# A change to a kernel

A Trainium2 kernel in raw Bass. Each change is traced through the code before it is run; then its result is given, and at the end why.

## The inputs

From the reference program:

~~~python
D_MODEL = 1024
BATCH = 1
SEQ = 256
DEPTH = 1
HEAD_DIM = 64
N_HEADS_MOBA = D_MODEL // HEAD_DIM // 2
N_HEADS_SWA = D_MODEL // HEAD_DIM // 2
N_KV_SWA = 2
N_HEADS = N_HEADS_MOBA + N_HEADS_SWA
D_MOBA = N_HEADS_MOBA * HEAD_DIM
D_SWA_Q = N_HEADS_SWA * HEAD_DIM
D_SWA_KV = N_KV_SWA * HEAD_DIM
D_MIX = D_MOBA + D_SWA_Q
D_IN = 3 * D_MOBA + D_SWA_Q + 2 * D_SWA_KV
MOBA_BLOCK = 256
MOBA_TOPK = 3
MOBA_QCHUNK = 32
SWA_WINDOW = 128
SWA_BLOCK = 128
REL_BUCKETS = 32
REL_MAX_DIST = 1024
N_EXPERTS = 32
TOP_K = 4
D_FF = 1024
SWIGLU_LIMIT = 7.0
SWIGLU_ALPHA = 1.702
EPS = 1e-5
NEG = -1e30
kernel_name = "hymba_moba_swa_sink_moe_adaln"
_drawn_inputs = setup_inputs
def setup_inputs(seed: int = 0) -> dict:
    key = jax.random.key(seed)
    ks = jax.random.split(key, 20)
    f32 = jnp.float32
    def nrm(k, shape, s):
        return jax.random.normal(k, shape, f32) * s
    return {
        "x": nrm(ks[0], (BATCH, SEQ, D_MODEL), 1.0),
        "c": nrm(ks[1], (BATCH, D_MODEL), 1.0),
        "g_attn": 1.0 + nrm(ks[2], (DEPTH, D_MODEL), 0.02),
        "w_ada": nrm(ks[3], (DEPTH, D_MODEL, 6 * D_MODEL), 0.5 * D_MODEL ** -0.5),
        "b_ada": nrm(ks[4], (DEPTH, 6 * D_MODEL), 0.02),
        "w_in": nrm(ks[5], (DEPTH, D_MODEL, D_IN), D_MODEL ** -0.5),
        "b_in": nrm(ks[6], (DEPTH, D_IN), 0.02),
        "w_out": nrm(ks[7], (DEPTH, D_MIX, D_MODEL), D_MIX ** -0.5),
        "b_out": nrm(ks[8], (DEPTH, D_MODEL), 0.02),
        "rel_table": nrm(ks[9], (REL_BUCKETS, N_HEADS), 0.5),
        "sinks": nrm(ks[10], (DEPTH, N_HEADS_SWA), 1.0),
        "g_ffn": 1.0 + nrm(ks[11], (DEPTH, D_MODEL), 0.02),
        "w_router": nrm(ks[12], (DEPTH, D_MODEL, N_EXPERTS), D_MODEL ** -0.5),
        "b_router": nrm(ks[13], (DEPTH, N_EXPERTS), 0.01),
        "w_gate_up": nrm(ks[14], (DEPTH, N_EXPERTS, D_MODEL, 2 * D_FF), D_MODEL ** -0.5),
        "b_gate_up": nrm(ks[15], (DEPTH, N_EXPERTS, 2 * D_FF), 0.02),
        "w_down": nrm(ks[16], (DEPTH, N_EXPERTS, D_FF, D_MODEL), D_FF ** -0.5),
        "b_down": nrm(ks[17], (DEPTH, N_EXPERTS, D_MODEL), 0.02),
        "g_final": 1.0 + nrm(ks[18], (D_MODEL,), 0.02),
    }
def setup_inputs(seed=0):
    import zlib
    import numpy as np
    out = dict(_drawn_inputs(seed))
    spreads = {}
    factors = {'g_attn': 7.695,
     'b_in': 6.587,
     'b_out': 5.025,
     'sinks': 23.02,
     'g_ffn': 3.731,
     'b_router': 5.731,
     'b_gate_up': 8.0,
     'b_down': 42.863,
     'g_final': 8.498}
    for name, (base, spread) in spreads.items():
        noise = np.random.default_rng([zlib.crc32(name.encode()), seed]).standard_normal(out[name].shape)
        drawn = base * np.exp(spread * noise) if base else spread * noise
        out[name] = __import__('jax').numpy.asarray(drawn.astype(out[name].dtype))
    for name, factor in factors.items():
        out[name] = (out[name] * factor).astype(out[name].dtype)
    return out
~~~

## The kernel

This version passes the check below. Parts that the changes do not touch are left out, as marked.

~~~python
from contextlib import ExitStack
import math
import concourse.bass as bass
from concourse import mybir
import numpy as np
P = 128
D = 1024
S = 256
TT = S // P
KT = D // P
DH = 64
NH = 16
NHM = 8
D_IN = 2304
NE = 32
TOPK = 4
FF = 1024
# ... lines 18 to 25 left out
SLOTS = 64
PB = 4
ROUNDS = S // SLOTS
RING = 8
CW = 512
EPB = 4
CPE = 6
ITERS = NE // EPB
HB = 4
QW = CW // 2
# ... lines 36 to 38 left out
ACT = mybir.ActivationFunctionType
AX = mybir.AxisListType
SHIFT_A, SCALE_A, GATE_A, SHIFT_F, SCALE_F, GATE_F = range(6)
# ... lines 42 to 50 stand in the diff
    exact = BUCKETS // 2
    for m in range(384):
        d = 255 - m
# ... lines 54 to 64 left out
def mask_rows():
    rows = np.zeros((2, NH), np.float32)
# ... lines 67 to 69 left out
def build(nc, x, vectors, w_ada, b_ada_row, w_in, b_in_row, w_out, b_out, rel_table,
          sinks, w_router, b_router, w_gate_up, b_gate_up, w_down, b_down, g_final, bucket_hot, masks,
          toeplitz, out):
    with ExitStack() as ctx:
        def sb(name, shape, dt=F32):
            return ctx.enter_context(nc.sbuf_tensor(name, shape, dt))
        def sem(name):
            return ctx.enter_context(nc.semaphore(name))
        bank = [ctx.enter_context(nc.psum_tensor(f"bank{i}", [P, 512], F32)) for i in range(8)]
        ring = sb("ring", [P, RING, KT, CW])
        x_rows = sb("x_rows", [P, TT, D])
        xn_rows = sb("xn_rows", [P, TT, D])
        hT = sb("hT", [P, KT, S])
        gates = sb("gates", [P, 2, D])
        ident = sb("ident", [P, P])
        ones = sb("ones", [P, P])
        earlier = sb("earlier", [P, P])
# ... lines 87 to 89 left out
        c_sb, ga_sb, gf_sb = col[:, 0:8], col[:, 8:16], col[:, 16:24]
        ba_sb, bi_sb = col[:, 24:72], col[:, 72:90]
        sc_sb = col[:, 90:98]
        nbq_sb = col[:, 98:106]
        mul_a, add_a = col[:, 106:114], col[:, 114:122]
        mul_f, add_f = col[:, 122:130], col[:, 130:138]
        stat = sb("stat", [P, 16])
        eps = stat[:, 14:15]
# ... lines 98 to 104 left out
        sinkexp = sb("sinkexp", [P, NHM, TT])
        peak = sb("peak", [1, 2], I32)
        prob = sb("prob", [P, PB, 384])
# ... lines 108 to 114 stand in the diff
        bias = late[:, 0:4096].rearrange("p (h n) -> p h n", h=NH)
        qT = late[:, 4096:6144].rearrange("p (b n) -> p b n", b=8)
        kT = late[:, 6144:7424].rearrange("p (b n) -> p b n", b=5)
        v_rows = late[:, 7424:8704].rearrange("p (t n) -> p t n", t=TT)
# ... lines 119 to 122 left out
        xT_e = piece(2 * KT * 2 * SLOTS).rearrange("p (b k n) -> p b k n", b=2, k=KT)
# ... lines 124 to 127 left out
        is_expert = piece(2 * SLOTS).rearrange("p (b n) -> p b n", b=2)
# ... lines 129 to 140 left out
        bgu = hT[:, :, :].rearrange("p k n -> p (k n)")
        chunk_in = [sem(f"chunk_in{i}") for i in range(RING)]
        chunk_used = sem("chunk_used")
        x_in, vec_in, same_in, hot_in = sem("x_in"), sem("vec_in"), sem("same_in"), sem("hot_in")
        line_out, bias_in, b_out_in = sem("line_out"), sem("bias_in"), sem("b_out_in")
        b_out_gated, b_out_added, pads = sem("b_out_gated"), sem("b_out_added"), sem("pads")
# ... lines 147 to 152 stand in the diff
        xn_ready, x_turned, hT_dve, hT_act = sem("xn_ready"), sem("x_turned"), sem("hT_dve"), sem("hT_act")
        mod_ready, ada_rows, ada_taken = sem("mod_ready"), sem("ada_rows"), sem("ada_taken")
        proj, proj_act, proj_dve = sem("proj"), sem("proj_act"), sem("proj_dve")
        scores, lows, exps, probs_ready = sem("scores"), sem("lows"), sem("exps"), sem("probs_ready")
        p_turned, pT_ready, o_ready, o_taken = sem("p_turned"), sem("pT_ready"), sem("o_ready"), sem("o_taken")
        mixed, x1_ready, xn1_ready, x1_turned = sem("mixed"), sem("x1_ready"), sem("xn1_ready"), sem("x1_turned")
        h2_dve, h2_act, logits_ready, top_ready = sem("h2_dve"), sem("h2_act"), sem("logits_ready"), sem("top_ready")
        top_exp, chosen_ready, places = sem("top_exp"), sem("chosen_ready"), sem("places")
        comb_ready, comb_turned, combT_ready = sem("comb_ready"), sem("comb_turned"), sem("combT_ready")
        routed = sem("routed")
        bdown_in, bgu_in = sem("bdown_in"), sem("bgu_in")
        picks, gathered, xT_ready = sem("picks"), sem("gathered"), sem("xT_ready")
        gate_cut, is_ready = sem("gate_cut"), sem("is_ready")
        sig_ready, act_ready = sem("sig_ready"), sem("act_ready")
        dve_e = sem("dve_e")
        act_turned, actT_ready, y_ready = sem("act_turned"), sem("actT_ready"), sem("y_ready")
        g_turned, gT_ready, scattered = sem("g_turned"), sem("gT_ready"), sem("scattered")
        moe_done, x2_ready, fin_ready = sem("moe_done"), sem("x2_ready"), sem("fin_ready")
        block = ctx.enter_context(nc.Block())
        G, U, T, Y = bank[4], bank[5], bank[6], bank[7]
        def wait_chunk(eng, n, it=None):
            landed = 16 * (n // RING + 1)
            eng.wait_ge(chunk_in[n % RING], landed if it is None else it * (16 * EPB * CPE // RING) + landed)
# ... lines 176 to 182 stand in the diff
        def job_signal(job):
            return (chunk_used if job % 2 else proj), 1
        def wait_job(eng, job):
            if job % 2:
                eng.wait_ge(chunk_used, JOB_CHUNK[job // 2] + 1)
            else:
                eng.wait_ge(proj, job // 2 + 1)
        def wait_experts(eng, it, e, chunks):
            eng.wait_ge(chunk_used, it * (EPB * CPE) + (PRE + CPE * e + chunks))
# ... lines 192 to 204 left out
        def _(sp):
# ... lines 206 to 222 left out
            def load_experts(it, p):
                for e in range(EPB):
                    for j in range(CPE):
# ... lines 226 to 231 left out
                        sp.dma_start(ring[:, n % RING], src.rearrange("a (k p) n -> p (a k) n", p=P)
                                     ).then_inc(chunk_in[n % RING], 16)
            all_rounds(sp, load_experts)
            for t in range(TT):
                sp.wait_ge(fin_ready, t + 1)
                sp.dma_start(out[t * P:(t + 1) * P, :], xn_rows[:, t, :]).then_inc(result_out, 16)
# ... lines 238 to 244 stand in the diff
            pool.affine_select(out=ident[:, :], in_=ones[:, :], compare_op=ALU.is_equal, fill=0.0,
                               base=0, pattern=[[-1, P]], channel_multiplier=1).then_inc(consts, 1)
            pool.affine_select(out=earlier[:, :], in_=ones[:, :], compare_op=ALU.is_gt, fill=0.0,
# ... lines 248 to 251 left out
            pool.dma_start(xn_rows[:, 0, :], b_out.partition_broadcast(P)).then_inc(b_out_in, 16)
            pool.wait_ge(b_out_in, 16)
            pool.wait_ge(ada_taken, 2)
            pool.tensor_tensor(xn_rows[:, 0, :], xn_rows[:, 0, :], gates[:, 0, :], ALU.mult).then_inc(b_out_gated, 1)
            pool.wait_ge(b_out_gated, 1)
            for t in range(TT):
# ... lines 258 to 280 stand in the diff
            pool.memset(slot_of[:, :, ROUNDS * NE:], -1.0).then_inc(pads, 1)
# ... lines 282 to 287 stand in the diff
        def _(a):
            a.dma_start(table_sb[0:BUCKETS, :], rel_table).then_inc(hot_in, 16)
            a.dma_start(table_sb[BUCKETS:BUCKETS + 2, :], masks).then_inc(hot_in, 16)
            a.dma_start(hot_sb, bucket_hot).then_inc(hot_in, 16)
            a.wait_ge(x_in, 16 * TT)
            for t in range(TT):
                a.activation(xn_rows[:, t, :], x_rows[:, t, :], ACT.Square,
                             accum_out=stat[:, t:t + 1]).then_inc(squares, 1)
# ... lines 296 to 310 left out
            for dst, src in ((sink_sb[:, :], sinks.partition_broadcast(P)),
                             (br_sb[:, :], b_router.partition_broadcast(P)),
                             (wr_sb[:, :, :], w_router.rearrange("(k p) n -> p k n", p=P))):
                a.dma_start(dst, src).then_inc(wr_in, 16)
            a.wait_ge(mod_ready, 1)
            for k in range(KT):
                if k % 4 == 0:
# ... lines 318 to 336 stand in the diff
                             scale=-1.0, accum_out=rowsum[:, h, 1:2])
                if h >= NHM:
                    sink = head_of(h) - NHM
# ... lines 340 to 342 left out
            def take_pT(h):
                a.wait_ge(p_turned, h + 1)
                if h >= 2:
# ... lines 346 to 354 stand in the diff
                a.activation(stat[:, 15:16], eps, ACT.Sqrt)
                for n, (half, t) in enumerate(order):
# ... lines 357 to 359 left out
                    a.activation(xg, x2, ACT.Square,
                                 accum_out=stat[:, 4 + 2 * t + half:5 + 2 * t + half]).then_inc(squares, 1)
# ... lines 362 to 365 left out
                    else:
                        a.wait_ge(first_half, before + t - TT + 1)
                        a.activation(stat[:, 10 + t:11 + t], stat[:, 5 + 2 * t:6 + 2 * t], ACT.Sqrt,
                                     bias=stat[:, 8 + t:9 + t], scale=1.0 / D).then_inc(roots, 1)
            rms_rows(x1_ready, X1_ORDER, 1, TT)
# ... lines 371 to 376 stand in the diff
                last.then_inc(h2_act, 1)
            for t in range(TT):
# ... lines 379 to 381 left out
            a.dma_start(bgu[0:NE, :], b_gate_up).then_inc(bgu_in, 16)
            a.wait_ge(comb_turned, 1)
            a.activation(combT, U[0:NE, 0:S], ACT.Copy).then_inc(combT_ready, 1)
            def experts(it, p):
                for e in range(EPB):
                    u, odd = divmod(e, 2)
# ... lines 388 to 404 left out
        def _(v):
            own = [0]
            def link(ins):
                own[0] += 1
                ins.then_inc(dve, 1)
                v.wait_ge(dve, own[0])
# ... lines 411 to 416 left out
            v.tensor_tensor(sc_sb, c_sb, sc_sb, ALU.mult).then_inc(sc_ready, 1)
            v.tensor_scalar(nbq_sb[:, 0:4], bi_sb[:, 0:4], -DH ** -0.5, None, ALU.mult)
            v.tensor_scalar(nbq_sb[:, 4:8], bi_sb[:, 12:16], -DH ** -0.5, None, ALU.mult)
            def ada_chunk(i):
# ... lines 421 to 427 stand in the diff
                link(v.tensor_scalar(acc, w[:, 0, :], sc_sb[:, 0:1], None, ALU.mult))
                for k in range(1, KT - 1):
                    link(v.scalar_tensor_tensor(acc, w[:, k, :], sc_sb[:, k:k + 1], acc, ALU.mult, ALU.add))
                v.scalar_tensor_tensor(acc, w[:, KT - 1, :], sc_sb[:, KT - 1:KT], acc, ALU.mult, ALU.add
                                       ).then_inc(ada_rows, 1)
# ... lines 433 to 435 left out
            v.wait_ge(chunk_used, 4)
            link(v.tensor_tensor(mul_a, bank[4][:, 0:8], ba_sb[:, SCALE_A * KT:(SCALE_A + 1) * KT], ALU.add))
            v.tensor_tensor(add_a, bank[4][:, 8:16], ba_sb[:, SHIFT_A * KT:(SHIFT_A + 1) * KT], ALU.add)
            v.scalar_tensor_tensor(mul_a, mul_a, 1.0, ga_sb, ALU.add, ALU.mult).then_inc(mod_ready, 1)
            v.wait_ge(mod_ready, 1)
            for k in range(KT):
                if k % 4 == 0:
# ... lines 443 to 461 stand in the diff
            ada_chunk(4)
            ada_chunk(5)
            take_gate(4)
            take_v(4)
# ... lines 466 to 472 stand in the diff
                    v.wait_ge(p_turned, h - PB + 1)
                hh = head_of(h)
# ... lines 475 to 480 left out
            def normalise(h):
# ... lines 482 to 484 left out
                link(v.reciprocal(rowsum[:, h, :], rowsum[:, h, :]))
                v.tensor_scalar(prob[:, h % PB, 0:256], prob[:, h % PB, 0:256], rowsum[:, h, 1:2], None, ALU.mult)
                v.tensor_scalar(prob[:, h % PB, 256:384], prob[:, h % PB, 256:384], rowsum[:, h, 0:1], None, ALU.mult
# ... lines 488 to 494 stand in the diff
            link(v.tensor_scalar(nsink_sb[:, :], sink_sb[:, :], -1.0, None, ALU.mult))
            for h in range(NH + 4):
                if h < NH:
                    logits(h)
                if 1 <= h <= NH:
# ... lines 500 to 505 stand in the diff
                    v.wait_ge(mixed, half + 1)
# ... lines 507 to 532 stand in the diff
                    last = v.tensor_scalar(hT[:, k, t * P:(t + 1) * P], turned[t][0][:, k * P:(k + 1) * P],
                                           mul_f[:, k:k + 1], add_f[:, k:k + 1], ALU.mult, ALU.add)
                last.then_inc(h2_dve, 1)
            v.wait_ge(pads, 3)
            for t in range(TT):
# ... lines 538 to 540 left out
                v.tensor_scalar(top_stat[:, t, 0:1], top8[:, t, 0:1], -1.0, None, ALU.mult).then_inc(top_ready, 1)
# ... lines 542 to 546 left out
            first = slot_of[:, :, 0:NE]
# ... lines 548 to 556 left out
            def weigh_tokens(first):
                for t in range(TT):
                    for i, at in ((0, first), (1, first + 1), (2, first)):
# ... lines 560 to 570 stand in the diff
            def experts(it, p):
                for e in range(EPB):
                    u, odd = divmod(e, 2)
                    before = it * (2 * EPB) + 2 * e
                    mark_expert((e + 1) % 2, p * EPB + (e + 1))
                    if odd:
                        v.wait_ge(g_turned, it * 2 + (u + 1))
                        pick_tokens(it * EPB + (e + 1))
                        weigh_tokens(it * EPB + (e + 1))
                    wait_experts(v, it, e, 2)
                    v.tensor_scalar(gate, G[:, :], LIMIT, None, ALU.min).then_inc(gate_cut, 1)
# ... lines 582 to 594 stand in the diff
                link(v.tensor_tensor(combine[:, t, :], combine[:, t, :], chosen[:, t, :], ALU.mult))
                link(v.tensor_reduce(top_stat[:, t, 1:2], combine[:, t, :], AX.X, ALU.add))
# ... lines 597 to 604 left out
            weigh_tokens(0)
            v.tensor_reduce(peak[0:1, 0:1], bank[3][0:1, 0:NE], AX.X, ALU.max)
# ... lines 607 to 614 stand in the diff
            for half, t in X2_ORDER:
                v.wait_ge(moe_done, t + 1)
# ... lines 617 to 619 left out
                v.tensor_tensor(x2, x2, xg, ALU.add).then_inc(x2_ready, 1)
# ... lines 621 to 626 left out
        def _(pe):
# ... lines 628 to 639 left out
            job = 0
            summed = 0
            def free_bank(job):
                if job >= 4:
                    before = job - 4
                    if before in (4, 5):
                        pe.wait_ge(proj_dve, before - 3)
                    else:
                        pe.wait_ge(proj_act, before + 1 if before < 4 else before - 1)
            def columns(n, blocks, job):
                for b0 in range(0, len(blocks), 2):
# ... lines 651 to 656 stand in the diff
                    job += 1
# ... lines 658 to 672 stand in the diff
                        last = pe.matmul(bank[4][:, at + m:at + m + 1], acc[:, m * P:(m + 1) * P],
                                         ones[:, 0:1], start=True, stop=True)
                    last.then_inc(chunk_used, 1)
            for i in range(4):
                ada_total(i)
# ... lines 678 to 684 stand in the diff
                    n += 1
                    continue
# ... lines 687 to 693 stand in the diff
                            last = pe.matmul(bank[job % 4][:, :], hT[:, k, t * P:(t + 1) * P], slot[:, k, :],
# ... lines 695 to 709 stand in the diff
                    pe.wait_ge(lows, h - 1)
                rows = slice(DH * (h % 2), DH * (h % 2) + DH)
# ... lines 712 to 715 left out
            def turn_p(h):
                pe.wait_ge(probs_ready, h + 1)
                if h >= 2:
                    pe.wait_ge(pT_ready, h - 1)
# ... lines 720 to 768 stand in the diff
                                            xn_rows[:, t, k * P:(k + 1) * P], ident[:, :])
# ... lines 770 to 780 stand in the diff
            pe.matmul(bank[2][:, NE:2 * NE], earlier[:, :], chosen[:, 1, :], start=False, stop=True)
            pe.matmul(bank[3][:, 0:NE], ones[:, :], chosen[:, 0, :], start=True, stop=False)
            pe.matmul(bank[3][:, 0:NE], ones[:, :], chosen[:, 1, :], start=False, stop=True).then_inc(places, 1)
            total = [[bank[2 * t + half] for half in range(2)] for t in range(TT)]
            def half_columns(rows, first, half):
                return rows[:, first:first + 2 * CW].rearrange("p (c h n) -> p h c n", c=2, h=2)[:, half]
            def gather():
                for k in range(KT):
# ... lines 789 to 795 stand in the diff
                        last = pe.matmul(total[t][half][:, :], gT[:, t, half, :], y_rows[:, half, :],
                                         start=False, stop=stop)
                    if stop:
# ... lines 799 to 825 stand in the diff
                        scatter(False)
                        pe.wait_ge(gate_cut, it * EPB + (e + 1))
                        for t in range(TT):
                            for s in range(2):
                                last = pe.transpose(G[:, (2 * t + s) * P:(2 * t + s + 1) * P],
                                                    put[:, t, s * SLOTS:s * SLOTS + P], ident[:, :])
# ... lines 832 to 847 stand in the diff
                        for k in range(KT):
                            blk, part = 2 * (k // 4) + k % 2, k % 4 // 2
                            for half in range(2):
                                rows = half ^ odd
# ... lines 852 to 855 left out
                        last.then_inc(chunk_used, 1)
# ... lines 857 to 875 left out
def kernel(x, c, g_attn, w_ada, b_ada, w_in, b_in, w_out, b_out, rel_table, sinks, g_ffn, w_router, b_router,
# ... lines 877 to 879 left out
    def columns(a, tiles):
        return np.ascontiguousarray(np.asarray(a).reshape(tiles, P).T)
# ... lines 882 to 911 left out
~~~

## The check

Each version is built for the chip and then run in the instruction-level simulator with its race detector on. The run must end, and the outputs must be finite and agree with the reference within bounds. A version can fail by a data race, a semaphore race, a deadlock, NaN or inf, wrong values, a read of memory that it has not written, or a refusal by the build. The simulator fills memory that was never written with NaN and refuses most reads of bytes that still belong to an earlier tile.

## Change 1, to the kernel above

~~~diff
--- before.py
+++ after.py
@@ -42,9 +42,9 @@
 ADA = [("ada", part * D + half * CW) for part in (SCALE_A, SHIFT_A, GATE_A, SHIFT_F, SCALE_F, GATE_F) for half in (0, 1)]
 GATE_CHUNKS = [i for i, (_, first) in enumerate(ADA) if first // D in (GATE_A, GATE_F)]
 Q_M, K_M, V_M, Q_S, KV_S = [("in", CW * i) for i in range(5)]
-HEAD_CHUNKS = (ADA[0:4] + [Q_M, K_M, ADA[4], V_M, ADA[5], Q_S, ADA[6], KV_S, ADA[7], ADA[8],
-                ("out", 0), ADA[9], ADA[10], ("out", CW), ADA[11]])
-POOL_ADA = 7, 8, 9
+HEAD_CHUNKS = ADA[0:4] + [Q_M, K_M, ADA[4], V_M, ADA[5], Q_S, ADA[6], KV_S, ADA[7],
+                          ("out", 0), ADA[8], ("out", CW), ADA[9], ADA[10], ADA[11]]
+POOL_ADA = 7, 8, 9, 11
 PRE = len(HEAD_CHUNKS)
 def bucket_table():
     hot = np.zeros((BUCKETS + 2, 384), np.float32)
@@ -108,7 +108,6 @@
         probT = sb("probT", [P, 2, 384])
         prob_flat = prob[:, :, :].rearrange("p a n -> p (a n)")
         ada_acc = prob_flat[:, 0:CW], prob_flat[:, CW:2 * CW]
-        pool_acc = xn_rows[:, 1, 0:CW], xn_rows[:, 1, CW:2 * CW]
         hot_sb = probT[0:BUCKETS + 2, 0, :]
         line_sb = probT[0:NH, 1, :]
         late = sb("late", [P, 8704])
@@ -147,6 +146,7 @@
         gfin_in, result_out, wr_in = sem("gfin_in"), sem("result_out"), sem("wr_in")
         consts, line_ready, line_copied = sem("consts"), sem("line_ready"), sem("line_copied")
         dve = sem("dve")
+        mod_f_ready = sem("mod_f_ready")
         pool_sum, pool_rows = sem("pool_sum"), sem("pool_rows")
         squares, first_half, roots = sem("squares"), sem("first_half"), sem("roots")
         sc_sig, sc_ready = sem("sc_sig"), sem("sc_ready")
@@ -176,7 +176,11 @@
         def chunk_no(kind):
             return HEAD_CHUNKS.index(kind)
         JOB_CHUNK = [chunk_no(kind) for kind in (Q_M, K_M, V_M, Q_S, KV_S)]
-        ADA_STEPS = {7: 9, 8: 16}
+        OUT_STEPS = {10: 0, 11: 1, 12: 2, 13: 3, 15: 4, 17: 5}
+        o_bank = bank[6]
+        job_bank = (bank[0], bank[1], bank[2], bank[3]) * 2 + (bank[6], bank[7])
+        mixer_bank = (bank[5], bank[7]), (bank[0], bank[1])
+        gate_bank = {4: bank[5], 5: bank[5], 10: bank[2], 11: bank[6]}
         turned = (bank[4], bank[6]), (bank[7], bank[5])
         X1_ORDER = ((0, 0), (0, 1), (1, 0), (1, 1))
         X2_ORDER = ((0, 0), (1, 0), (0, 1), (1, 1))
@@ -238,7 +242,17 @@
             sp.wait_ge(result_out, 16 * TT)
         @block.gpsimd
         def _(pool):
-            pool_steps = 0
+            pool_steps = [0]
+            def pool_ada_chunk(i):
+                n = chunk_no(ADA[i])
+                wait_chunk(pool, n)
+                w = ring[:, n % RING]
+                pool.tensor_tensor(w, w, sc_sb.unsqueeze(2).broadcast_to([P, KT, CW]), ALU.mult).then_inc(pool_sum, 1)
+                for rows in (4, 2, 1):
+                    pool_steps[0] += 1
+                    pool.wait_ge(pool_sum, pool_steps[0])
+                    pool.tensor_tensor(w[:, 0:rows], w[:, 0:rows], w[:, rows:2 * rows], ALU.add
+                                       ).then_inc(pool_sum if rows > 1 else pool_rows, 1)
             pool.memset(eps, EPS).then_inc(consts, 1)
             pool.memset(ones[:, :], 1.0).then_inc(consts, 1)
             pool.wait_ge(consts, 2)
@@ -258,23 +272,8 @@
                 pool.tensor_tensor(x_rows[:, t, :], x_rows[:, t, :], xn_rows[:, 0, :], ALU.add
                                    ).then_inc(b_out_added, 1)
             pool.wait_ge(sc_ready, 1)
-            for i in POOL_ADA:
-                n = chunk_no(ADA[i])
-                wait_chunk(pool, n)
-                w = ring[:, n % RING]
-                pool.tensor_tensor(w, w, sc_sb.unsqueeze(2).broadcast_to([P, KT, CW]), ALU.mult).then_inc(pool_sum, 1)
-                rows = KT // 2
-                while rows >= 1:
-                    pool_steps += 1
-                    pool.wait_ge(pool_sum, pool_steps)
-                    if rows > 1:
-                        pool.tensor_tensor(w[:, 0:rows], w[:, 0:rows], w[:, rows:2 * rows], ALU.add
-                                           ).then_inc(pool_sum, 1)
-                    else:
-                        if i == POOL_ADA[-1]:
-                            pool.wait_ge(chunk_used, chunk_no(ADA[i - 2]) + 1)
-                        pool.tensor_tensor(pool_acc[i % 2], w[:, 0], w[:, 1], ALU.add).then_inc(pool_rows, 1)
-                    rows //= 2
+            for i in POOL_ADA[:-1]:
+                pool_ada_chunk(i)
             pool.wait_ge(scores, NH)
             pool.memset(y_rows, 0.0).then_inc(y_ready, 1)
             pool.memset(gT, 0.0).then_inc(gT_ready, 1)
@@ -282,6 +281,7 @@
             pool.memset(weight_of[:, :, ROUNDS * NE:], 0.0).then_inc(pads, 1)
             pool.wait_ge(o_ready, NH)
             pool.memset(logit[:, :, NE:NE + 4], BIG).then_inc(pads, 1)
+            pool_ada_chunk(POOL_ADA[-1])
             pool.wait_ge(scattered, 1)
             pool.dma_start(gfin, g_final.partition_broadcast(P)).then_inc(gfin_in, 16)
         @block.scalar
@@ -318,19 +318,22 @@
                     a.wait_ge(x_turned, 3 + k // 4)
                 last = a.activation(hT[:, k, P:2 * P], bank[2 + k // 4][:, (k % 4) * P:(k % 4 + 1) * P],
                                     ACT.Identity, bias=add_a[:, k:k + 1], scale=mul_a[:, k:k + 1])
-            last.then_inc(hT_act, 1)
-            for job, dst, blk, bias_col, n in ((0, qT, 0, 0, 2), (1, qT, 2, 2, 2), (2, kT, 0, 4, 2), (3, kT, 2, 6, 2),
-                                               (6, qT, 4, 4, 2), (7, qT, 6, 6, 2), (8, kT, 4, 16, 1)):
+                if k % 4 == 3:
+                    last.then_inc(hT_act, 1)
+            def take_job(job, dst, blk, bias_col, n):
                 wait_job(a, job)
                 for j in range(n):
                     b_sb = (nbq_sb if dst is qT else bi_sb)[:, bias_col + j:bias_col + j + 1]
                     to, frm = (ap.rearrange("p (t n) -> p t n", t=TT)
-                               for ap in (dst[:, blk + j, :], bank[job % 4][:, j * S:(j + 1) * S]))
+                               for ap in (dst[:, blk + j, :], job_bank[job][:, j * S:(j + 1) * S]))
                     if dst is qT:
                         frm = frm[:, :, ::-1]
                     last = a.activation(to, frm, ACT.Identity,
                                         bias=b_sb, scale=-DH ** -0.5 if dst is qT else 1.0)
                 last.then_inc(proj_act, 1)
+            for job, dst, blk, bias_col, n in ((0, qT, 0, 0, 2), (1, qT, 2, 2, 2), (2, kT, 0, 4, 2), (3, kT, 2, 6, 2),
+                                               (6, qT, 4, 4, 2), (7, qT, 6, 6, 2)):
+                take_job(job, dst, blk, bias_col, n)
             def exp_head(h):
                 a.wait_ge(lows, h + 1)
                 a.activation(prob[:, h % PB, 0:256], prob[:, h % PB, 0:256], ACT.Exp, bias=lowest[:, h, 1:2],
@@ -346,9 +349,12 @@
                     a.wait_ge(o_ready, h - 1)
                 a.activation(probT[:, h % 2, :], bank[2 + h % 2][:, 0:384], ACT.Copy).then_inc(pT_ready, 1)
             a.wait_ge(wr_in, 16 * 3)
+            a.activation(stat[:, 15:16], eps, ACT.Exp)
             for h in range(NH + 2):
                 if h < NH:
                     exp_head(h)
+                if h == 1:
+                    take_job(8, kT, 4, 16, 1)
                 if h >= 2:
                     take_pT(h - 2)
             def rms_rows(ready, order, pieces, before):
@@ -371,6 +377,7 @@
             a.dma_start(bdown_sb, b_down).then_inc(bdown_in, 16)
             for t in range(TT):
                 a.wait_ge(x1_turned, 2 * t + 2)
+                a.wait_ge(mod_f_ready, 1)
                 for k in range(4, KT):
                     last = a.activation(hT[:, k, t * P:(t + 1) * P], turned[t][1][:, (k % 4) * P:(k % 4 + 1) * P],
                                         ACT.Identity, bias=add_f[:, k:k + 1], scale=mul_f[:, k:k + 1])
@@ -421,7 +428,7 @@
                 n = chunk_no(ADA[i])
                 wait_chunk(v, n)
                 acc, w = ada_acc[i % 2], ring[:, n % RING]
-                if i > POOL_ADA[-1]:
+                if i > 6:
                     v.wait_ge(p_turned, NH)
                 elif i >= 2:
                     v.wait_ge(chunk_used, chunk_no(ADA[i - 2]) + 1)
@@ -443,19 +450,20 @@
                     v.wait_ge(x_turned, 1 + k // 4)
                 last = v.tensor_scalar(hT[:, k, 0:P], bank[k // 4][:, (k % 4) * P:(k % 4 + 1) * P],
                                        mul_a[:, k:k + 1], add_a[:, k:k + 1], ALU.mult, ALU.add)
-            last.then_inc(hT_dve, 1)
+                if k % 4 == 3:
+                    last.then_inc(hT_dve, 1)
             def take_gate(i):
                 v.wait_ge(chunk_used, chunk_no(ADA[i]) + 1)
                 g = gates[:, i // 10, (i % 2) * CW:(i % 2 + 1) * CW]
-                v.tensor_tensor(g, bank[5][:, :], g, ALU.add).then_inc(ada_taken, 1)
+                v.tensor_tensor(g, gate_bank[i][:, :], g, ALU.add).then_inc(ada_taken, 1)
             def take_v(job):
                 wait_job(v, job)
                 if job == 9:
                     for t in range(TT):
-                        last = v.tensor_tensor(v_rows[:, t, 512:640], bank[1][:, t * P:(t + 1) * P],
+                        last = v.tensor_tensor(v_rows[:, t, 512:640], job_bank[job][:, t * P:(t + 1) * P],
                                                v_rows[:, t, 512:640], ALU.add)
                 else:
-                    last = v.tensor_tensor(v_rows[:, job - 4, 0:512], bank[job % 4][:, :], v_rows[:, job - 4, 0:512],
+                    last = v.tensor_tensor(v_rows[:, job - 4, 0:512], job_bank[job][:, :], v_rows[:, job - 4, 0:512],
                                            ALU.add)
                 last.then_inc(proj_dve, 1)
             v.wait_ge(same_in, 16 * 6)
@@ -466,7 +474,6 @@
             ada_chunk(6)
             take_v(5)
             take_gate(5)
-            take_v(9)
             def logits(h):
                 v.wait_ge(scores, h + 1)
                 if h >= PB:
@@ -488,7 +495,8 @@
                                 ).then_inc(probs_ready, 1)
             def take_o(blk):
                 v.wait_ge(o_ready, 2 * blk + 2)
-                to, frm = (ap.rearrange("p (t n) -> p t n", t=TT) for ap in (hT[:, blk, :], bank[6 + blk % 2][:, 0:S]))
+                to, frm = (ap.rearrange("p (t n) -> p t n", t=TT)
+                           for ap in (hT[:, blk, :], o_bank[:, S * (blk % 2):S * (blk % 2 + 1)]))
                 v.tensor_copy(to, frm[:, :, ::-1]).then_inc(o_taken, 1)
             v.wait_ge(bias_in, 16)
             v.wait_ge(wr_in, 16 * 3)
@@ -500,6 +508,8 @@
                     normalise(h - 1)
                 if h >= 5 and h % 2 == 1:
                     take_o((h - 5) // 2)
+                if h == 5:
+                    take_v(9)
             v.wait_ge(b_out_added, TT)
             def residual(half, t):
                 if t == 0:
@@ -507,26 +517,27 @@
                 else:
                     v.wait_ge(chunk_used, chunk_no(("out", half * CW)) + 1)
                 cols = slice(half * CW, (half + 1) * CW)
-                link(v.tensor_tensor(xn_rows[:, t, cols], bank[2 * t + half][:, :], gates[:, 0, cols], ALU.mult))
+                link(v.tensor_tensor(xn_rows[:, t, cols], mixer_bank[half][t][:, :], gates[:, 0, cols], ALU.mult))
                 v.tensor_tensor(x_rows[:, t, cols], x_rows[:, t, cols], xn_rows[:, t, cols], ALU.add
                                 ).then_inc(x1_ready, 1)
-            ada_chunk(10)
-            residual(0, 0)
-            ada_chunk(11)
-            v.wait_ge(chunk_used, chunk_no(ADA[9]) + 1)
-            residual(0, 1)
-            v.tensor_tensor(add_f, bank[4][:, 16:24], ba_sb[:, SHIFT_F * KT:(SHIFT_F + 1) * KT], ALU.add)
-            link(v.tensor_tensor(mul_f, bank[4][:, 24:32], ba_sb[:, SCALE_F * KT:(SCALE_F + 1) * KT], ALU.add))
-            link(v.scalar_tensor_tensor(mul_f, mul_f, 1.0, gf_sb, ALU.add, ALU.mult))
-            take_gate(10)
-            residual(1, 0)
-            residual(1, 1)
-            take_gate(11)
-            for t in range(TT):
+            def normalise_rows(t):
                 v.wait_ge(roots, 2 + t)
                 link(v.reciprocal(stat[:, 12 + t:13 + t], stat[:, 10 + t:11 + t]))
                 v.tensor_scalar(xn_rows[:, t, :], x_rows[:, t, :], stat[:, 12 + t:13 + t], None, ALU.mult
                                 ).then_inc(xn1_ready, 1)
+            residual(0, 0)
+            residual(0, 1)
+            ada_chunk(10)
+            residual(1, 0)
+            normalise_rows(0)
+            residual(1, 1)
+            v.wait_ge(chunk_used, chunk_no(ADA[9]) + 1)
+            v.tensor_tensor(add_f, bank[4][:, 16:24], ba_sb[:, SHIFT_F * KT:(SHIFT_F + 1) * KT], ALU.add)
+            link(v.tensor_tensor(mul_f, bank[4][:, 24:32], ba_sb[:, SCALE_F * KT:(SCALE_F + 1) * KT], ALU.add))
+            v.scalar_tensor_tensor(mul_f, mul_f, 1.0, gf_sb, ALU.add, ALU.mult).then_inc(mod_f_ready, 1)
+            normalise_rows(1)
+            take_gate(10)
+            v.wait_ge(mod_f_ready, 1)
             for t in range(TT):
                 v.wait_ge(x1_turned, 2 * t + 1)
                 for k in range(4):
@@ -560,11 +571,14 @@
                         v.tensor_scalar(put[:, t, i * SLOTS:(i + 1) * SLOTS], slot_no[:, :],
                                         slot_of[:, t, bass.ds(at, 1)], weight_of[:, t, bass.ds(at, 1)],
                                         ALU.is_equal, ALU.mult)
-            def take_xT(b):
+            def take_xT(b, pairs):
                 for k in range(KT):
+                    if k % 4 == 0:
+                        v.wait_ge(gathered, 2 * pairs + (k // 4 + 1))
                     last = v.tensor_scalar(xT_e[:, b, k, :], (G, Y)[k // 4][:, (k % 4) * P:(k % 4 + 1) * P],
                                            mul_f[:, k:k + 1], add_f[:, k:k + 1], ALU.mult, ALU.add)
-                last.then_inc(xT_ready, 1)
+                    if k % 4 == 3:
+                        last.then_inc(xT_ready, 1)
             def mark_expert(b, e):
                 v.tensor_copy(is_expert[:, b, :], ident[:, bass.ds(e, 1)].broadcast_to([P, SLOTS])
                               ).then_inc(is_ready, 1)
@@ -582,13 +596,12 @@
                     v.wait_ge(gate_cut, it * EPB + (e + 1))
                     v.wait_ge(sig_ready, it * EPB + (e + 1))
                     v.tensor_tensor(gate, gate, sig, ALU.mult).then_inc(dve_e, 1)
+                    if odd:
+                        take_xT((u + 1) % 2, it * 2 + (u + 1))
                     wait_experts(v, it, e, 4)
                     v.tensor_scalar(up, U[:, :], LIMIT, -LIMIT, ALU.min, ALU.max).then_inc(dve_e, 1)
                     v.wait_ge(dve_e, before + 2)
                     v.scalar_tensor_tensor(act, up, 1.0, gate, ALU.add, ALU.mult).then_inc(act_ready, 1)
-                    if odd:
-                        v.wait_ge(gathered, it * 2 + (u + 2))
-                        take_xT((u + 1) % 2)
             pick_tokens(0)
             for t in range(TT):
                 v.wait_ge(top_exp, t + 1)
@@ -607,8 +620,8 @@
             for r in range(1, ROUNDS):
                 last = v.tensor_scalar(slot_of[:, :, r * NE:(r + 1) * NE], first, float(r * SLOTS), None, ALU.subtract)
             last.then_inc(routed, 1)
-            v.wait_ge(gathered, 1)
-            take_xT(0)
+            take_gate(11)
+            take_xT(0, 0)
             v.wait_ge(routed, 1)
             all_rounds(v, experts)
             v.wait_ge(gfin_in, 16)
@@ -651,6 +664,9 @@
                     free_bank(job)
                     for j, w_of in enumerate(blocks[b0:b0 + 2]):
                         for k in range(KT):
+                            if job == 0 and j == 0 and k == 4:
+                                pe.wait_ge(hT_dve, 2)
+                                pe.wait_ge(hT_act, 2)
                             last = pe.matmul(bank[job % 4][:, j * S:(j + 1) * S], w_of(k), hT[:, k, :],
                                              start=(k == 0), stop=(k == KT - 1))
                     last.then_inc(*job_signal(job))
@@ -658,15 +674,15 @@
                 return job
             def ada_total(i):
                 if i in POOL_ADA:
-                    acc = pool_acc[i % 2]
-                    pe.wait_ge(pool_rows, i - POOL_ADA[0] + 1)
+                    acc = ring[:, chunk_no(ADA[i]) % RING, 0]
+                    pe.wait_ge(pool_rows, POOL_ADA.index(i) + 1)
                 else:
                     acc = ada_acc[i % 2]
-                    pe.wait_ge(ada_rows, i + 1 if i < POOL_ADA[0] else i + 1 - len(POOL_ADA))
+                    pe.wait_ge(ada_rows, i + 1 if i < 7 else 8)
                 if i in GATE_CHUNKS:
-                    if i != GATE_CHUNKS[0]:
-                        pe.wait_ge(ada_taken, GATE_CHUNKS.index(i))
-                    pe.matmul(bank[5][:, :], ones[:, :], acc, start=True, stop=True).then_inc(chunk_used, 1)
+                    if i == 5:
+                        pe.wait_ge(ada_taken, 1)
+                    pe.matmul(gate_bank[i][:, :], ones[:, :], acc, start=True, stop=True).then_inc(chunk_used, 1)
                 else:
                     at = 4 * (i if i < 4 else i - 2)
                     for m in range(HB):
@@ -678,7 +694,7 @@
             n = 4
             pe.wait_ge(hT_dve, 1)
             pe.wait_ge(hT_act, 1)
-            for kind in HEAD_CHUNKS[n:chunk_no(KV_S) + 1]:
+            for kind in HEAD_CHUNKS[n:chunk_no(KV_S)]:
                 slot = ring[:, n % RING]
                 if kind in ADA:
                     ada_total(ADA.index(kind))
@@ -687,7 +703,7 @@
                 wait_chunk(pe, n)
                 if kind in (Q_M, K_M, Q_S):
                     job = columns(n, [lambda k, m=m: slot[:, k, m * P:(m + 1) * P] for m in range(HB)], job)
-                elif kind == V_M:
+                else:
                     for t in range(TT):
                         free_bank(job)
                         for k in range(KT):
@@ -695,15 +711,6 @@
                                              start=(k == 0), stop=(k == KT - 1))
                         last.then_inc(*job_signal(job))
                         job += 1
-                else:
-                    job = columns(n, [lambda k: slot[:, k, 0:P]], job)
-                    free_bank(job)
-                    for t in range(TT):
-                        for k in range(KT):
-                            last = pe.matmul(bank[job % 4][:, t * P:(t + 1) * P], hT[:, k, t * P:(t + 1) * P],
-                                             slot[:, k, P:2 * P], start=(k == 0), stop=(k == KT - 1))
-                    last.then_inc(*job_signal(job))
-                    job += 1
                 n += 1
             def score(h):
                 if h >= 2:
@@ -720,49 +727,86 @@
                 for to, frm in ((0, 256), (128, 0), (256, 128)):
                     last = pe.transpose(bank[2 + h % 2][:, to:to + P], prob[:, h % PB, frm:frm + P], ident[:, :])
                 last.then_inc(p_turned, 1)
-            def values(h):
-                pe.wait_ge(pT_ready, h + 1)
-                blk, half = divmod(h, 2)
-                if half == 0 and blk >= 2:
+            def values(blk):
+                pe.wait_ge(pT_ready, 2 * blk + 2)
+                if blk >= 2:
                     pe.wait_ge(o_taken, blk - 1)
-                o = bank[6 + blk % 2][DH * half:DH * half + DH, 0:S]
-                v0 = h * DH if h < NHM else 512 + half * DH
-                pe.matmul(o, v_rows[:, 0, v0:v0 + DH], probT[:, h % 2, 0:256], start=True, stop=False)
-                pe.matmul(o[:, P:2 * P], v_rows[:, 1, v0:v0 + DH], probT[:, h % 2, 256:384], start=False, stop=True
-                          ).then_inc(o_ready, 1)
-            pe.wait_ge(proj_act, 7)
-            pe.wait_ge(proj_dve, 3)
+                if blk == NHM // 2:
+                    pe.wait_ge(proj_dve, 3)
+                o = o_bank[:, S * (blk % 2):S * (blk % 2 + 1)]
+                for t in range(TT):
+                    for half in range(2):
+                        h = 2 * blk + half
+                        v0 = h * DH if h < NHM else 512 + half * DH
+                        last = pe.matmul(o[DH * half:DH * half + DH, t * P:S], v_rows[:, t, v0:v0 + DH],
+                                         probT[:, half, 256 * t:256 + 128 * t], start=(t == 0), stop=(t == 1))
+                        if t == 1:
+                            last.then_inc(o_ready, 1)
+            def kv_piece(i):
+                n = chunk_no(KV_S)
+                w = ring[:, n % RING]
+                if i == 0:
+                    wait_chunk(pe, n)
+                if i < 2:
+                    for k in range(4 * i, 4 * i + 4):
+                        last = pe.matmul(job_bank[8][:, 0:S], w[:, k, 0:P], hT[:, k, :],
+                                         start=(k == 0), stop=(k == KT - 1))
+                    if i == 1:
+                        last.then_inc(*job_signal(8))
+                else:
+                    t = i - 2
+                    for k in range(KT):
+                        last = pe.matmul(job_bank[9][:, t * P:(t + 1) * P], hT[:, k, t * P:(t + 1) * P],
+                                         w[:, k, P:2 * P], start=(k == 0), stop=(k == KT - 1))
+                    if t == 1:
+                        last.then_inc(*job_signal(9))
+            def project(half, k, t):
+                n = chunk_no(("out", half * CW))
+                last = pe.matmul(mixer_bank[half][t][:, :], hT[:, k, t * P:(t + 1) * P], ring[:, n % RING, k, :],
+                                 start=(k == 0), stop=(k == KT - 1))
+                if k == KT - 1:
+                    last.then_inc(mixed if t == 0 else chunk_used, 1)
+            pe.wait_ge(proj_act, 4)
+            pe.wait_ge(proj_dve, 2)
             for h in range(NH + 3):
                 if h < NH:
                     score(h)
+                if h == 2:
+                    pe.wait_ge(proj_act, 6)
                 if 2 <= h < NH + 2:
                     turn_p(h - 2)
-                if h >= 3:
-                    values(h - 3)
-                for i, step in ADA_STEPS.items():
-                    if h == step:
-                        ada_total(i)
-                        n += 1
-            pe.wait_ge(o_taken, NHM)
-            for kind in HEAD_CHUNKS[n:]:
-                if kind in ADA:
-                    ada_total(ADA.index(kind))
-                    n += 1
-                    continue
-                half = kind[1] // CW
-                wait_chunk(pe, n)
+                if h == 4:
+                    pe.wait_ge(proj_act, 7)
+                if h >= 4 and h % 2 == 0:
+                    values((h - 4) // 2)
+                if h < 4:
+                    kv_piece(h)
+                if h == 9:
+                    ada_total(7)
+                if h in OUT_STEPS:
+                    k = OUT_STEPS[h]
+                    if k == 0:
+                        wait_chunk(pe, chunk_no(("out", 0)))
+                        pe.wait_ge(ada_taken, 2)
+                        pe.wait_ge(proj_dve, 3)
+                    pe.wait_ge(o_taken, k + 1)
+                    for t in range(TT):
+                        project(0, k, t)
+            for k in range(6, KT):
+                pe.wait_ge(o_taken, k + 1)
                 for t in range(TT):
-                    for k in range(KT):
-                        last = pe.matmul(bank[2 * t + half][:, :], hT[:, k, t * P:(t + 1) * P],
-                                         ring[:, n % RING, k, :], start=(k == 0), stop=(k == KT - 1))
-                    last.then_inc(mixed if t == 0 else chunk_used, 1)
-                n += 1
-            assert n == PRE
+                    project(0, k, t)
+            ada_total(8)
+            wait_chunk(pe, chunk_no(("out", CW)))
+            for t in range(TT):
+                for k in range(KT):
+                    project(1, k, t)
+            ada_total(9)
             for t in range(TT):
                 pe.wait_ge(xn1_ready, t + 1)
+                if t == 1:
+                    ada_total(10)
                 for half in range(2):
-                    if turned[t][half] is bank[5]:
-                        pe.wait_ge(ada_taken, 4)
                     for j in range(4):
                         k = 4 * half + j
                         last = pe.transpose(turned[t][half][:, j * P:(j + 1) * P],
@@ -770,11 +814,13 @@
                     last.then_inc(x1_turned, 1)
             for t in range(TT):
                 pe.wait_ge(h2_dve, t + 1)
-                pe.wait_ge(h2_act, t + 1)
                 for k in range(KT):
+                    if k == 4:
+                        pe.wait_ge(h2_act, t + 1)
                     last = pe.matmul(bank[t][:, 0:NE], hT[:, k, t * P:(t + 1) * P], wr_sb[:, k, :],
                                      start=(k == 0), stop=(k == KT - 1))
                 last.then_inc(logits_ready, 1)
+            ada_total(11)
             pe.wait_ge(chosen_ready, TT)
             pe.matmul(bank[2][:, 0:NE], earlier[:, :], chosen[:, 0, :], start=True, stop=True)
             pe.matmul(bank[2][:, NE:2 * NE], ones[:, :], chosen[:, 0, :], start=True, stop=False)
@@ -789,7 +835,8 @@
                     for t in range(TT):
                         last = pe.matmul((G, Y)[k // 4][:, (k % 4) * P:(k % 4 + 1) * P], xn_rows[:, t, k * P:(k + 1) * P],
                                          pick[:, t, :], start=(t == 0), stop=(t == TT - 1))
-                last.then_inc(gathered, 1)
+                    if k % 4 == 3:
+                        last.then_inc(gathered, 1)
             def scatter(stop):
                 for t in range(TT):
                     for half in range(2):
@@ -799,27 +846,32 @@
                         last.then_inc(moe_done, 1)
                 if not stop:
                     last.then_inc(scattered, 1)
+            def products(e, it, g, to, second_half):
+                odd = e % 2
+                for half in range(2):
+                    pe.matmul(to[half * SLOTS:(half + 1) * SLOTS, :], is_expert[:, e % 2, :],
+                              half_columns(bgu, g * FF, half), start=True, stop=False)
+                for c in range(2):
+                    n = PRE + CPE * e + 2 * g + c
+                    wait_chunk(pe, n, it)
+                    for k in range(KT):
+                        if c == 0 and k == 4 and second_half is not None:
+                            pe.wait_ge(xT_ready, second_half)
+                        for half in range(2):
+                            last = pe.matmul(to[half * SLOTS:(half + 1) * SLOTS, c * QW:(c + 1) * QW],
+                                             xT_e[:, e // 2 % 2, k, odd * SLOTS:(odd + 1) * SLOTS],
+                                             ring[:, n % RING, k, half * QW:(half + 1) * QW],
+                                             start=False, stop=(c == 1 and k == KT - 1))
+                    last.then_inc(chunk_used, 1)
             def experts(it, p):
                 for e in range(EPB):
                     u, odd = divmod(e, 2)
                     first = PRE + CPE * e
                     pe.wait_ge(is_ready, it * EPB + (e + 1))
+                    half_of_xT = 2 * (it * 2 + u)
                     if not odd:
-                        pe.wait_ge(xT_ready, it * 2 + (u + 1))
-                    for g, to in enumerate((G, U)):
-                        for half in range(2):
-                            pe.matmul(to[half * SLOTS:(half + 1) * SLOTS, :], is_expert[:, e % 2, :],
-                                      half_columns(bgu, g * FF, half), start=True, stop=False)
-                        for c in range(2):
-                            n = first + 2 * g + c
-                            wait_chunk(pe, n, it)
-                            for k in range(KT):
-                                for half in range(2):
-                                    last = pe.matmul(to[half * SLOTS:(half + 1) * SLOTS, c * QW:(c + 1) * QW],
-                                                     xT_e[:, u % 2, k, odd * SLOTS:(odd + 1) * SLOTS],
-                                                     ring[:, n % RING, k, half * QW:(half + 1) * QW],
-                                                     start=False, stop=(c == 1 and k == KT - 1))
-                            last.then_inc(chunk_used, 1)
+                        pe.wait_ge(xT_ready, half_of_xT + 1)
+                    products(e, it, 0, G, None if odd else half_of_xT + 2)
                     pe.wait_ge(y_ready, it * EPB + (e + 1))
                     if not odd:
                         pe.wait_ge(gT_ready, it * 2 + (u + 1))
@@ -832,16 +884,16 @@
                         last.then_inc(g_turned, 1)
                     else:
                         pe.wait_ge(gate_cut, it * EPB + (e + 1))
-                        pe.wait_ge(gT_ready, it * 2 + (u + 2))
                         pe.wait_ge(picks, it * 2 + (u + 2))
                         gather()
+                    products(e, it, 1, U, None)
                     pe.wait_ge(act_ready, it * EPB + (e + 1))
                     for j in range(4):
                         last = pe.transpose(T[:, j * P:(j + 1) * P], act[:, j * P:(j + 1) * P], ident[:, :])
                     last.then_inc(act_turned, 1)
                     pe.wait_ge(actT_ready, it * EPB + (e + 1))
                     if odd:
-                        pe.wait_ge(xT_ready, it * 2 + (u + 2))
+                        pe.wait_ge(xT_ready, half_of_xT + 4)
                     for c in range(2):
                         n = first + 4 + c
                         wait_chunk(pe, n, it)
~~~

### Trace

1. Hunks in diff order.
 - `HEAD_CHUNKS`, `POOL_ADA`: chunk order, and Pool takes chunk 11.
 - `pool_acc` removed; `mod_f_ready` added.
 - `OUT_STEPS`: the attention steps at which `project` runs; `o_bank = bank[6]`, `job_bank`, `mixer_bank`, `gate_bank`: PSUM bank assignment.
 - Pool: `pool_ada_chunk` sums in place into the ring slot; chunk 11 moves late.
 - ScalarE: `hT_act` is signalled twice, job 8 is taken at h == 1, a dummy Exp is added, and `mod_f_ready` is waited on.
 - VectorE: `hT_dve` twice, gate and V banks, `take_v(9)` at h == 5, `take_o` from halves of bank 6, residual and normalise reordered, `take_xT` split, `take_gate(11)` late.
 - PE: KV in pieces, `values` per pair, `project` interleaved, ada totals moved, `products` split, `gather` signals twice.

2. Chunk order and `chunk_used`. The new indices are ADA 0-3 at 0-3, Q_M 4, K_M 5, ADA4 6, V_M 7, ADA5 8, Q_S 9, ADA6 10, KV_S 11, ADA7 12, out0 13, ADA8 14, out1 15, ADA9 16, ADA10 17, ADA11 18, so PRE = 19. PE increments run: four totals give 4; jobs 1, 3, ADA4, job 5, ADA5, job 7, ADA6 give 11; job 9 from `kv_piece(3)` gives 12; `ada_total(7)` at h = 9 gives 13; `project(0, 7, 1)` gives 14; ADA8 15; out1 16; ADA9 17; ADA10 18; ADA11 19. Each value equals chunk index + 1, so `wait_job` and the residual waits match.

3. Jobs and banks. Jobs 0-7 use banks 0-3 twice under `free_bank`. Job 8 writes bank 6 and job 9 bank 7. `pe.wait_ge(proj_dve, 2)` frees banks 0 and 1 before the scores; `pe.wait_ge(proj_act, 6)` at h == 2 frees banks 2 and 3 before `turn_p(0)`; `pe.wait_ge(proj_act, 7)` at h == 4 empties bank 6 before `values(0)`. SWA heads start at h = 8, after those waits, and `values(4)` waits `proj_dve` 3. These are closed.

4. Could the attention loop deadlock? `take_job(8)` needs `proj` 5, signalled by `kv_piece(1)` at PE h = 1, with no need of later ScalarE work. At PE h = 4, `values(0)` waits `pT_ready` 2, which `take_pT(1)` gives at ScalarE h = 3; that needs `lows` 4, hence score 3, already issued. `take_pT(2)` waits `o_ready` 1, given by the t = 1, half = 0 matmul, after which probT slot 0 has no reader left, since TensorE matmuls complete in program order. `take_v(9)` at VectorE h = 5 needs `chunk_used` 12 from PE h = 3. The loop advances.

5. Are the halves of bank 6 safe? `o = o_bank[:, S * (blk % 2):S * (blk % 2 + 1)]`: block 0 uses columns 0:256 and block 1 uses 256:512 of the same bank. Before, blocks alternated between banks 6 and 7. VectorE at h = 5 runs `logits(5)`, `normalise(4)`, then `take_o(0)`, which waits `o_ready` 2 and reads bank 6. PE at h = 6 runs `score(6)` (waits `lows` 5), `turn_p(4)` (waits `probs_ready` 5 and `pT_ready` 3), then `values(1)`. Its waits are `pT_ready` 4, and `o_taken` only `if blk >= 2`.

6. Following those waits back: `pT_ready` 4 comes from `take_pT(3)`, from `turn_p(3)`, from `normalise(3)` at VectorE h = 4. `probs_ready` 5 comes from `normalise(4)`, which stands before `take_o(0)`. None has `take_o(0)` behind it. So the block 1 matmuls may write bank 6 while VectorE copies block 0 out of it. All four quadrants are touched on both sides. The Trainium skill's PSUM page says that a TensorE write and a VectorE read of one bank × quadrant collide even at disjoint columns, and asks for guarding by bank. This pair is unordered: a PSUM bank conflict. The same holds for later pairs; for block 2, `o_taken` 1 covers block 0's copy but leaves block 1's copy open.

7. Values inside a block: half 0 writes partitions 0:64 and half 1 writes 64:128, in different quadrants. Each starts at t = 0 over 256 columns and accumulates 128:256 at t = 1. The bits cleared by block 1 belong to a closed group of block 0. The arithmetic is sound.

8. Mixer banks. Out0 goes to banks 5 and 7; `ada_taken` 2 and `proj_dve` 3 are waited on at k == 0. Out1 uses banks 0 and 1, whose last logits readers precede the `o_taken` 8 already waited on. hT block 0 is rewritten by `take_o(0)` only after `values(0)`, which follows every `kv_piece`. No conflict is found there.

9. The reordered modulation needs bank 4. `ada_total` places chunks 6 to 9 at columns 16, 20, 24, 28 of bank 4. VectorE now runs `residual(1, 0)`, `normalise_rows(0)`, `residual(1, 1)`, waits `chunk_used` 17, then reads `bank[4][:, 16:24]` and `bank[4][:, 24:32]`. `normalise_rows(0)` increments `xn1_ready` to 1 before those reads.

10. What holds PE off bank 4? After `ada_total(9)` it executes `pe.wait_ge(xn1_ready, t + 1)` with t = 0 and transposes into `turned[0][0]`, which is `bank[4]`; j = 0 covers columns 0:128. Neither `mod_f_ready` nor anything else later than `xn1_ready` 1 is waited on there. In the old order both reads stood before every `xn1_ready` increment, so that wait covered them.

11. Timeline: with `xn1_ready` at 1 and ADA9 summed, PE may start at once, while VectorE still has two `residual(1, 1)` operations before reading columns 16:32. The same bytes are written and read with no order. If PE goes first, `add_f` and `mul_f` take transposed activations and the outputs go wrong too. The ScalarE wait on `mod_f_ready` protects only the use of `mul_f` and `add_f`, not the bank 4 source.

12. Remaining places, briefly. `ada_rows` reaches 8 with chunks 0-6 and 10, matching `else 8`. `pool_rows` 1 to 4 match `POOL_ADA.index(i) + 1`. Chunk 10's total goes to bank 2, taken before `chosen_ready` lets PE write it again. Chunk 11's goes to bank 6 after `h2_act` 2. `gathered` runs 2·pairs + 1 and + 2, and `xT_ready` 2 per pair with `half_of_xT + 4` for the next pair; the counts agree.

13. Weighing: no cycle and no illegal operand appears in the printed lines. Two unordered pairs remain: bank 6 in attention (steps 5-6), met first, and the plain overlapping bytes of bank 4 (steps 9-11). Both are missing happens-before edges, so a race detector should stop the run; wrong values could be the consequence if it did not. The forecast is a data race.

Verdict before the run: it fails with a data race (chance of passing: 4 in 100).

### Result

The version failed with a data race.

~~~text
PsumBankConflict: PSUM bank conflict (core 0): PE WRITE(bank6) and the earlier DVE READ(bank6) both use PSUM bank 6, partitions 0-31, and nothing orders them: the earlier instruction is DVE instruction #118 and engine PE is only synchronized with DVE instructions through #117.
Prior Instruction I-1192 : DVE TensorCopy wait:S[o_ready]>=2 out=[dt.float32@hT_set:[[2048, 128], [1, 256]]] in=[dt.float32@bank6_set+127:[[512, 128], [128, 2], [-1, 128]]]  update:S[o_taken]++1
Current Instruction I-2291 :  PE Matmult wait:S[pT_ready]>=4 out=[dt.float32@bank6_set+256:[[512, 64], [1, 256]]] in=[dt.float32@probT_set:[[768, 128], [1, 256]], dt.float32@late_set+7552:[[8704, 128], [1, 64]]] start_tensor_calc=True stop_tensor_calc=False tile_size=(128, 64) tile_position=(0, 0) 
~~~

## Trying a fix

Steps 5 and 6 found this: `I-1192` is `take_o(0)`, DVE #118, reading bank 6 from +127; `I-2291` is `values(1)` writing at +256 with only `pT_ready` 4, hence #117. `values` needs `o_taken` `blk`; steps 9 to 11's bank 4 transposes need `mod_f_ready`.

~~~diff
--- before.py
+++ after.py
@@ -730,6 +730,6 @@
             def values(blk):
                 pe.wait_ge(pT_ready, 2 * blk + 2)
-                if blk >= 2:
-                    pe.wait_ge(o_taken, blk - 1)
+                if blk >= 1:
+                    pe.wait_ge(o_taken, blk)
                 if blk == NHM // 2:
                     pe.wait_ge(proj_dve, 3)
@@ -803,4 +803,5 @@
                     project(1, k, t)
             ada_total(9)
+            pe.wait_ge(mod_f_ready, 1)
             for t in range(TT):
                 pe.wait_ge(xn1_ready, t + 1)
~~~

Each block now starts after the previous block's copy has left bank 6. `take_o(blk - 1)` stands at VectorE step 2·blk + 3 and needs only scores through that step, so PE step 2·blk + 4 can wait for it. `mod_f_ready` needs nothing from PE beyond `chunk_used` 17, out by `ada_total(9)`. No cycle is seen. The remaining risk is the left-out expert and routing lines, where the dropped `gT_ready` wait could expose another race. Chance of passing: 80 in 100.

The patched version passed the check.

The run confirms both waits together; neither was tested alone, and the patched version was not run on a chip. It cures the fault, giving up the overlap of a block's matmuls with the previous block's copy. #117 comes from `probs_ready` 5, not "only `pT_ready` 4". "needs only scores" omits `o_ready` 2·blk. The forecast's `gT_ready` risk guessed at left-out lines.

## Why change 1 failed

The rule, on the Trainium skill's PSUM page, is that accesses by two engines to one bank × quadrant need an order, even at disjoint columns.

In the kernel before the change, `bank[6 + blk % 2]` put neighbouring blocks in different banks, so a wait that covered the copy of block `blk - 2` was sufficient.

On a chip the results can be harmed: the PSUM page gives `PSUM_COLLISION` and mostly wrong data for the reader when such accesses overlap. That overlap was not run.

The trace in hindsight. The forecast was right, by the real cause. Steps 5 and 6 decided it, correctly placing `normalise(4)` as the last VectorE work PE had waited for.

Recounted: `chunk_used` runs to 19, `pT_ready` 4 comes from `take_pT(3)`, which waits for `turn_p(3)`, and chunks 6 to 9 land at columns 16, 20, 24 and 28.

The failing run settles bank 6 only. The second fault, bank 4 in steps 9 to 11, follows from the printed code but no run reported it. The patched version orders it as well, with a wait for `mod_f_ready` before the transposes, so its pass does not show what the bank 6 wait alone would have given.

Steps 3 and 8 take the scores' banks from left-out lines.

To carry over. When results that alternated between two PSUM banks are packed into column halves of one, recount each reuse wait per bank × quadrant: a wait covering the block two back leaves the previous block's reader on another engine unordered, unless another wait covers it.
